# A change to a kernel

A Trainium2 kernel in Tile for eight cores. Each change is traced through the code before it is run; then its result is given, and at the end why.

## The inputs

From the reference program:

~~~python
D_MODEL = 2048
BATCH = 1
SEQ = 256
DEPTH = 2
GRID_W = 64
CTX_LEN = 256
N_MIXERS = 2
EPS = 1e-6
RWKV_HEAD = 64
RWKV_HEADS = D_MODEL // RWKV_HEAD
RWKV_LORA = max(32, int(round(1.8 * D_MODEL ** 0.5 / 32)) * 32)
RWKV_GN_EPS = 64e-5
N_SHIFT_TARGETS = 6
RET_HEADS = 8
RET_QK_HEAD = D_MODEL // RET_HEADS
RET_V_DIM = 2 * D_MODEL
RET_V_HEAD = RET_V_DIM // RET_HEADS
RET_IN_DIM = 2 * D_MODEL + 2 * RET_V_DIM
RET_CHUNK = 64
ROPE_BASE = 10000.0
N_RWKV_LAYERS = (DEPTH + N_MIXERS - 1) // N_MIXERS
N_RET_LAYERS = DEPTH // N_MIXERS
kernel_name = "hybrid_rwkv7_retention_dit_trunk"
F32 = jnp.float32
_first_inputs = setup_float32
~~~

The reference program's inputs, by name, type and shape, before any split over the cores:

~~~text
x: bfloat16 [1, 256, 2048]
c: bfloat16 [1, 2048]
ctx: bfloat16 [1, 256, 2048]
c_ctx: bfloat16 [2048]
ada_w: bfloat16 [2, 2048, 6144]
ada_b: bfloat16 [2, 6144]
norm_g: bfloat16 [2, 2048]
rk_mix: bfloat16 [1, 6, 2048]
rk_w_in: bfloat16 [1, 4, 2048, 2048]
rk_w0: bfloat16 [1, 2, 2048]
rk_w1: bfloat16 [1, 2, 2048, 96]
rk_w2: bfloat16 [1, 2, 96, 2048]
rk_a0: bfloat16 [1, 2, 2048]
rk_a1: bfloat16 [1, 2, 2048, 96]
rk_a2: bfloat16 [1, 2, 96, 2048]
rk_k_k: bfloat16 [1, 2048]
rk_k_a: bfloat16 [1, 2048]
rk_r_k: bfloat16 [1, 32, 64]
rk_ln_g: bfloat16 [1, 2048]
rk_ln_b: bfloat16 [1, 2048]
rk_w_out: bfloat16 [1, 2048, 2048]
rt_w_in: bfloat16 [1, 2048, 12288]
rt_decay_logit: bfloat16 [1, 2, 8]
rt_gn_g: bfloat16 [1, 4096]
rt_w_out: bfloat16 [1, 4096, 2048]
final_g: bfloat16 [2048]
~~~

## The kernel

This version passes the check below. Parts that the changes do not touch are left out, as marked.

~~~python
import contextlib
import math
import numpy as np
from concourse import mybir
import concourse.bass as bass
BF = mybir.dt.bfloat16
F16 = mybir.dt.float16
F32 = mybir.dt.float32
AF = mybir.ActivationFunctionType
OP = mybir.AluOpType
AX = mybir.AxisListType
P = 128
C8 = ("core_a", "core_b", "hbm")
GRP = [list(range(8))]
# ... lines 15 to 34 left out
    same = (s // 64) == (t // 64)
# ... lines 36 to 59 left out
def kernel(tc, ins, outs):
    nc = tc.nc
    V, S, PL, T = nc.vector, nc.scalar, nc.gpsimd, nc.tensor
# ... lines 63 to 77 left out
    sb = tc.alloc_tile_pool(name="sb", bufs=1)
    pp = tc.alloc_tile_pool(name="pp", bufs=1, space=bass.MemoryType.PSUM)
    dp = sb
    def psA():
        return pp.tile([P, 512], F32, tag="pa", bufs=3, name="psa")
    def psB():
        return pp.tile([P, 512], F32, tag="pb", bufs=5, name="psb")
    def psBh(dt):
        return pp.tile([P, 1024], dt, tag="pb", bufs=5, name="psbh")
    def psX():
        return psB()
    def w4(shape, dt=BF):
        return sb.tile(shape, dt, tag="w4", bufs=8, name="w4")
    def q4(shape, dt):
        return sb.tile(shape, dt, tag="q4", bufs=6, name="q4")
    clk = [0.0]
    def mm_(out_, **k):
        clk[0] += 0.016 + 0.47e-3 * math.prod(out_.shape[1:])
        return tc.keep_in_program_order(T.matmul(out_, **k))
# ... lines 97 to 99 left out
    flags, held = {}, {}
    CAP = {"pre": 1, "st2": 1, "T": 2}
    def setf(f, lat=0.0):
        flags[f] = clk[0] + lat
    def unlock(l):
        held[l] -= 1
    def run(*gens):
        live = [[g_, 0.0, None] for g_ in gens]
        while live:
            pick, best = None, None
            for st in live:
                c_ = st[2]
                if c_ is None:
                    t_ = st[1]
                elif c_[0] == "w":
                    if c_[1] not in flags:
                        continue
                    t_ = max(st[1], flags[c_[1]])
                else:
                    if held.get(c_[1], 0) >= CAP[c_[1]]:
                        continue
                    t_ = st[1]
                if t_ <= clk[0]:
                    pick = st
                    break
                if best is None or t_ < best[0]:
                    best = (t_, st)
            if pick is None:
                assert best is not None, "streams are stuck"
                clk[0], pick = best
            if pick[2] is not None and pick[2][0] == "l":
                held[pick[2][1]] = held.get(pick[2][1], 0) + 1
            pick[2] = None
            r_ = next(pick[0], "end")
            if r_ == "end":
                live = [st for st in live if st is not pick]
            elif isinstance(r_, tuple):
                pick[2] = r_
            else:
                pick[1] = clk[0] + (r_ or 0.0)
# ... lines 140 to 143 left out
    def pl_ts(*a, **k):
        return tc.keep_in_program_order(PL.tensor_scalar(*a, **k))
    idb = sb.tile([P, P], BF, name="idb")
# ... lines 147 to 209 left out
        S.activation(o_, t, AF.Sqrt, scale=mul, bias=eps[add][0:n_])
# ... lines 211 to 226 left out
        ps = psBh(BF)
# ... lines 228 to 242 left out
        for l, th in keys:
# ... lines 244 to 253 left out
    cc0 = stack0.enter_context(tc.collective(replica_groups=GRP, shared_outs=[ada0[:], lora[0:96], ada1[:]], sems=3))
    hT = sb.tile([P, 16, 512], F16, tag="hT", bufs=1, name="hT")
    ssq = sb.tile([P, 4], F32, name="ssq")
    dgs = sb.tile([P, 4, P], F16, tag="be", bufs=2, name="dgs")
# ... lines 258 to 272 left out
    def xdiag(n):
        ac_(ssq[:, n : n + 1], ssq[:, n : n + 1], AF.Sqrt, scale=1.0 / 2048, bias=eps[1e-6][:])
        V.reciprocal(ssq[:, n : n + 1], ssq[:, n : n + 1])
        V.tensor_scalar(dgs[:, n, :], idh[:], ssq[:, n : n + 1], None, op0=OP.mult)
    def xtrans(g, k2):
        ps = psB()
        for i in range(2):
            kt = k2 * 2 + i
            for n in range(2):
                mm_(ps[:, (i * 2 + n) * P : (i * 2 + n + 1) * P], lhsT=xt[g * 2 + n][:, kt * P : (kt + 1) * P], rhs=dgs[:, g * 2 + n, :], start=True, stop=True)
        evac(hT[:, 2 * k2 : 2 * k2 + 2, g * 256 : (g + 1) * 256], ps[:].rearrange("p (k t) -> p k t", k=2))
    def bcast0(sem, o_, i_, rep_):
        inc = cc0.remote_dma_broadcast_einops(o_, i_, remote_sem=cc0.sems[sem], repeat=rep_)
# ... lines 286 to 297 left out
    inc0 = bcast0(0, ada0[:].rearrange("p r a v -> p r (a v)"), adao[:, 0:4, :].rearrange("p a v -> p (a v)"), "R p f -> S p R f")
    win = {}
    def load_win(j, ws=None):
        win[j] = []
        for h in range(2):
            w = ws[h] if ws else w4([P, 8, 256])
            nc.sync.dma_start(out=w[:], in_=ins["rk_w_in"][0, j].rearrange("(k p) n -> p k n", p=P)[:, 8 * h : 8 * h + 8, :])
            win[j].append(w)
    win1 = [w4([P, 8, 256]) for _ in range(2)]
# ... lines 307 to 315 left out
    lt0 = sb.tile([P, 512], F16, name="lt0")
# ... lines 317 to 319 left out
    for i, (nm, bn_) in enumerate((("rk_w2", "rk_w0"), ("rk_a2", "rk_a0"))):
        nc.sync.dma_start(out=w2t[0:96, i * 2 : i * 2 + 2, :], in_=ins[nm][0].rearrange("d r n -> r d n"))
        nc.sync.dma_start(out=w2t[96:97, i * 2 : i * 2 + 2, :], in_=ins[bn_][0:1])
    for i, nm in enumerate(("rk_k_k", "rk_k_a", "rk_r_k", "rk_ln_g", "rk_ln_b")):
# ... lines 324 to 329 left out
    cc0.wait_inc(cc0.sems[0], inc0, acquire=[ada0[:]])
    G0, S0 = mk_gs("0", colB[:, 0:16], ada0[:, :, 0:2, :], ada0[:, :, 2:4, :])
    for kt in range(16):
        hh = hT[:, kt, 0:256]
        if kt % 8 in (1, 3, 6):
            ac_(hh, hh, AF.Identity, scale=G0[:, kt, 0:1], bias=S0[:, kt, 0:1])
        elif kt % 8 == 4:
            pl_ts(hh, hh, G0[:, kt, 0:1], S0[:, kt, 0:1], op0=OP.mult, op1=OP.add)
        else:
            tc.keep_in_program_order(V.tensor_scalar(hh, hh, G0[:, kt, 0:1], S0[:, kt, 0:1], op0=OP.mult, op1=OP.add))
    for k2 in range(8):
        ps = psB()
        for i in range(2):
            kt = k2 * 2 + i
            for n in range(2):
                mm_(ps[:, (i * 2 + n) * P : (i * 2 + n + 1) * P], lhsT=xt[2 + n][:, kt * P : (kt + 1) * P], rhs=dgs[:, 2 + n, :], start=True, stop=True)
        for i in range(2):
            kt = k2 * 2 + i
            hh = hT[:, kt, 256:512]
            pi = ps[:, i * 256 : i * 256 + 256]
            if i == 0:
                V.tensor_scalar(hh, pi, G0[:, kt, 1:2], S0[:, kt, 1:2], op0=OP.mult, op1=OP.add)
            else:
                S.activation(hh, pi, AF.Identity, scale=G0[:, kt, 1:2], bias=S0[:, kt, 1:2])
    ac_(ldum[:], eps[1e-6][:], AF.Tanh)
    dxT = sb.tile([P, 16, 512], F16, tag="dxT", bufs=1, name="dxT")
    SUB = OP.subtract
    def neg(k0, k1, sl):
        V.tensor_scalar(dxT[:, k0:k1, sl], hT[:, k0:k1, sl], -1.0, None, op0=OP.mult)
    def diff(k0, k1, dst0, src0, ln):
        e = pl_tt if dst0 < 256 and k0 in (4, 8) else V.tensor_tensor
        e(dxT[:, k0:k1, dst0 : dst0 + ln], hT[:, k0:k1, src0 : src0 + ln], hT[:, k0:k1, dst0 : dst0 + ln], op=SUB)
    diff(0, 4, 1, 0, 255)
    neg(0, 4, slice(0, 1))
    diff(4, 8, 1, 0, 255)
    neg(4, 8, slice(0, 1))
    diff(8, 12, 0, 1, 255)
    neg(8, 12, slice(255, 256))
    diff(12, 16, 0, 1, 255)
    neg(12, 16, slice(255, 256))
    diff(0, 4, 257, 256, 255)
    neg(0, 4, slice(256, 512, 64))
    diff(4, 8, 256, 257, 255)
    neg(4, 8, slice(319, 512, 64))
    diff(8, 12, 320, 256, 192)
    neg(8, 12, slice(256, 320))
    diff(12, 16, 256, 320, 192)
    neg(12, 16, slice(448, 512))
    def mixcol(j, kt):
        return colA[:, 32 + j * 16 + kt : 33 + j * 16 + kt]
    def project(j, done, pool=(0, 1, 2, 3)):
        def mix(b4):
            t = q4([P, 4, 512], F16)
            if j >= 2:
                kt = b4 * 4
                for i in range(2):
                    S.activation(t[:, i, :], dxT[:, kt + i, :], AF.Copy, scale=mixcol(j, kt + i))
                for i in range(2, 4):
                    pl_ts(t[:, i, :], dxT[:, kt + i, :], mixcol(j, kt + i), 0.0, op0=OP.mult, op1=OP.add)
                V.tensor_tensor(t[:, 0:3], t[:, 0:3], hT[:, kt : kt + 3, :], op=OP.add)
                pl_tt(t[:, 3, :], t[:, 3, :], hT[:, kt + 3, :], op=OP.add)
                return t
            for i in range(4):
                kt = b4 * 4 + i
                if i == 0 or (i == 3 and (b4 % 2 or b4 not in pool)):
                    V.tensor_scalar(t[:, i, :], dxT[:, kt, :], mixcol(j, kt), None, op0=OP.mult)
                elif i == 1 or b4 not in pool:
                    S.activation(t[:, i, :], dxT[:, kt, :], AF.Copy, scale=mixcol(j, kt))
                else:
                    pl_ts(t[:, i, :], dxT[:, kt, :], mixcol(j, kt), 0.0, op0=OP.mult, op1=OP.add)
            V.tensor_tensor(t[:], t[:], hT[:, b4 * 4 : b4 * 4 + 4, :], op=OP.add)
            return t
        nxt = mix(0)
        yield
        pa = [psA(), psA()]
        for b4 in range(4):
            xm, nxt = nxt, (mix(b4 + 1) if b4 < 3 else None)
            for i in range(4):
                kt = b4 * 4 + i
                for n in range(4):
                    mm_(pa[n // 2][:, (n % 2) * 256 : (n % 2) * 256 + 256], lhsT=xm[:, i, n * P : (n + 1) * P], rhs=win[j][kt // 8][:, kt % 8, :], start=(kt == 0 and n % 2 == 0), stop=(kt == 15 and n % 2 == 1))
                if kt == 15:
                    done(pa)
                yield
    def tok(dt, name, extra=(), **kw):
        return sb.tile([P, 4, *extra, 256], dt, name=name, **kw)
    k_t = tok(F16, "k_t", tag="k_t", bufs=1)
    kk = tok(F16, "kk", tag="kk", bufs=1)
    nkk = tok(F16, "nkk", tag="nkk", bufs=1)
    nrm = sb.tile([P, 16], F32, name="nrm")
    def done_k(pk):
# ... lines 421 to 430 left out
        ac_(ldum[:], eps[1e-6][:], AF.Tanh)
# ... lines 432 to 436 left out
    r_t = tok(F16, "r_t", tag="r_t", bufs=1)
# ... lines 438 to 441 left out
    def done_v(pv_):
        for h in range(2):
            vh = v_t[:, 2 * h : 2 * h + 2, :].rearrange("p n c -> p (n c)")
            S.copy(vh, pv_[h][:])
            vm = sb.tile([P, 8], F32, tag="bsum", bufs=2, name="vm")
            V.reduce_sum(vm[:], pv_[h][:].rearrange("p (g c) -> p g c", c=64), axis=AX.X)
            V.scalar_tensor_tensor(
# ... lines 449 to 459 stand in the diff
        pl_tt(rr, kds[:, ns, :], r_t[:, ns, :], op=OP.mult)
        pl_tt(rr, rr, bc[:, 2:3, :].to_broadcast([P, 2, 256]), op=OP.mult)
        bsum = sb.tile([P, 8], F32, tag="bsum", bufs=2, name="bsum")
        V.reduce_sum(bsum[:], rr.rearrange("p n (h c) -> p (n h) c", c=64), axis=AX.X)
        yield 4.0
        pl_tt(rr.rearrange("p n (h c) -> p (n h) c", c=64), v_t[:, ns, :].rearrange("p n (h c) -> p (n h) c", c=64), bcl(bsum[:], 64), op=OP.mult)
        pl_tt(rr, rr, bc[:, 4:5, :].to_broadcast([P, 2, 256]), op=OP.add)
    def gated(h):
        ns = slice(2 * h, 2 * h + 2)
        V.tensor_tensor(ad_s[:, ns, :], ad_s[:, ns, :], lg_s[:, ns, :], op=OP.mult)
        V.tensor_tensor(lg_s[:, ns, :], lg_s[:, ns, :], bc[:, 3:4, :].to_broadcast([P, 2, 256]), op=OP.mult)
    gk, gr = project(1, done_k, (3,)), project(0, done_r, ())
    next(gk)
    hm = sb.tile([P, 16, 2, 32], F16, tag="GM0", bufs=1, name="hm")
    dm = sb.tile([P, 16, 2, 32], F16, tag="GM1", bufs=1, name="dm")
    xls = []
    for g in range(2):
        S.copy(hm[:, :, g, :], hT[:, :, bass.ds(pid * 32 + g * 256, 32)])
        S.copy(dm[:, :, g, :], dxT[:, :, bass.ds(pid * 32 + g * 256, 32)])
    lo = sb.tile([96, 4, 64], F16, name="lo")
    psl = psB()
    for i in range(2):
        xl = sb.tile([P, 16, 64], F16, tag=f"GM{2 + i}", bufs=1, name="xl")
        xls.append(xl)
        (pl_tt if i else V.tensor_tensor)(xl[:], dm[:].rearrange("p k g t -> p k (g t)"), bcl(colA[:, 32 + (4 + i) * 16 : 48 + (4 + i) * 16], 64), op=OP.mult)
        (pl_tt if i else V.tensor_tensor)(xl[:], xl[:], hm[:].rearrange("p k g t -> p k (g t)"), op=OP.add)
    for _ in range(10):
        next(gk)
    for i in range(2):
        for d in range(2):
            x = i * 2 + d
            for kt in range(16):
                mm_(psl[0:96, x * 64 : x * 64 + 64], lhsT=w1t[x][:, kt, :], rhs=xls[i][:, kt, :], start=(kt == 0), stop=(kt == 15))
    next(gr)
    S.activation(lo[:, 0:2, :], psl[0:96, 0:128].rearrange("p (x t) -> p x t", t=64), AF.Tanh)
    ac_(ldum[:], eps[1e-6][:], AF.Sqrt)
    V.tensor_copy(lo[:, 2:4, :], psl[0:96, 128:256].rearrange("p (x t) -> p x t", t=64))
    incl = bcast0(1, lora[0:96].rearrange("p x g t -> p (x g) t"), lo[:].rearrange("p x (g t) -> p (x g) t", g=2), "R p x t -> S p x (R t)")
    win2 = [w4([P, 8, 256]) for _ in range(2)]
# ... lines 499 to 506 left out
    for _ in gk:
        pass
    cc0.wait_inc(cc0.sems[1], incl, acquire=[lora[0:96]])
    tc.keep_in_program_order(V.tensor_scalar(bc[:, 2:5, :], bc[:, 2:5, :], 0.5, None, op0=OP.mult))
    hka = sb.tile([P, 256], F16, name="hka")
    omka = sb.tile([P, 256], F16, name="omka")
    tc.keep_in_program_order(V.tensor_scalar(hka[:], bc[:, 1, :], 0.5, None, op0=OP.mult))
    tc.keep_in_program_order(V.tensor_scalar(omka[:], bc[:, 1, :], -0.5, 1.0, op0=OP.mult, op1=OP.add))
# ... lines 515 to 524 left out
    GM = [sb.tile([P, 8, 2, P], BF, name=f"GM{n}") for n in range(4)]
# ... lines 526 to 528 left out
    NT = [GM[n][:, :, 0, 0:64] for n in range(4)]
    MK = [GM[n][:, :, 1, 0:64] for n in range(4)]
    RB = [GM[n][:, :, 0, 64:128] for n in range(4)]
    RK = [GM[n][:, :, 1, 64:128] for n in range(4)]
# ... lines 533 to 537 left out
    def pre(n):
        lsl = (n // 2, slice((n % 2) * P, (n % 2) * P + P))
        pw, pa_ = psB(), psB()
        for d in range(2):
            mm_(pw[:, d * 256 : d * 256 + 256], lhsT=lora[:, d, lsl[0], lsl[1]], rhs=w2t[:, d, :], start=True, stop=True)
        tw = sb.tile([P, 2, 256], F16, tag="tw", bufs=2, name="tw")
        S.activation(tw[:].rearrange("p d c -> p (d c)"), pw[:], AF.Tanh, scale=0.5)
        for d in range(2):
            mm_(pa_[:, d * 256 : d * 256 + 256], lhsT=lora[:, 2 + d, lsl[0], lsl[1]], rhs=w2t[:, 2 + d, :], start=True, stop=True)
        ta = sb.tile([P, 2, 256], F16, tag="a_", bufs=3, name="ta")
        S.activation(ta[:].rearrange("p d c -> p (d c)"), pa_[:], AF.Tanh, scale=0.5)
        yield 1.3 if n else 3.5
        bn = sb.tile([P, 2, 256], F16, tag="a_", bufs=3, name="bn")
        V.scalar_tensor_tensor(bn[:], ta[:], 1.0, b2(nkk[:, n, :]), op0=OP.add, op1=OP.mult)
        kd = sb.tile([P, 2, 256], F16, tag="a_", bufs=3, name="kd")
        V.tensor_tensor(kd[:], ta[:], b2(hka[:]), op=OP.mult)
        V.tensor_tensor(kd[:], kd[:], b2(omka[:]), op=OP.add)
        V.tensor_tensor(kd[:], kd[:], b2(k_t[:, n, :]), op=OP.mult)
        pl_tt(kds[:, n, :], kd[:, 0, :], kd[:, 1, :], op=OP.add)
        pss = []
        for i, (mf, mr) in enumerate(((LE, GE), (LT, GT), (GT, LT))):
            ps = psB()
            mm_(ps[:, 0:256], lhsT=mf, rhs=tw[:, 0, :], start=True, stop=True)
            mm_(ps[:, 256:512], lhsT=mr, rhs=tw[:, 1, :], start=True, stop=True)
            pss.append(ps)
        psw = psB()
        for d in range(2):
            for ct in range(2):
                mm_(psw[:, (d * 2 + ct) * 2 : (d * 2 + ct) * 2 + 2], lhsT=tw[:, d, ct * P : (ct + 1) * P], rhs=CIND, start=True, stop=True)
        S.activation(WC[:, :, n, :], psw[:, 0:8].rearrange("p (a q) -> p a q", q=2), AF.Exp, scale=-hc, bias=hc64[:])
        yield 0.3
        def ex(i, sg_, tg="eb", bufs=4):
            e = sb.tile([P, 2, 256], BF, tag=tg, bufs=bufs, name=tg)
            for d in range(2):
                S.activation(e[:, d, :], pss[i][:, d * 256 : d * 256 + 256], AF.Exp, scale=sg_ * hc, bias=cbias[:, (0 if sg_ > 0 else 1), 2 * i + d : 2 * i + d + 1])
# ... lines 573 to 575 left out
        al, be, ka = tmp("al"), tmp("be"), tmp("ka")
# ... lines 577 to 588 left out
    def st2(n):
        epl, be, ka, tmp = PRE[n]
# ... lines 591 to 594 left out
        for dst, pair in ((tB, (be, ka)), (tA[n], (al, ro))):
            ps = psBh(BF)
            for dc in range(4):
                for k3 in range(2):
                    tp_(ps[:, (dc * 2 + k3) * P : (dc * 2 + k3 + 1) * P], pair[k3][:, dc // 2, (dc % 2) * P : (dc % 2 + 1) * P], idb[:])
            S.copy(dst[:].rearrange("p a b t -> p (a b t)"), ps[:])
            yield 0.5
        for d in range(2):
            mask = (MASKF if d == 0 else MASKR).unsqueeze(1).to_broadcast([P, 4, P])
            ps2 = [psX(), psX()]
            for ct in range(2):
                for bk in range(2):
                    for hh in range(2):
                        for q in range(2):
                            mm_(
# ... lines 610 to 615 left out
            for hh in range(2):
                u0 = (d * 2 + hh) * 2
                V.tensor_tensor(
                    GM[n][:, u0 : u0 + 2].rearrange("p c b t -> p (c b) t"), ps2[hh][:, 0:512].rearrange("p (x t) -> p x t", t=P), mask, op=OP.mult
                )
            yield 0.2
    def umm(ps, lhs, rhs):
        for u in range(8):
            for q in range(2):
                qs = slice(q * 64, q * 64 + 64)
                mm_(ps[qs, u * 64 : u * 64 + 64], lhsT=lhs(u, qs), rhs=rhs(u, qs), start=True, stop=True)
# ... lines 627 to 633 left out
        return sb.tile([P, 8, 64], BF, tag=nm, bufs=3, name=nm)
    def v8(ps):
        return ps[:, 0:512].rearrange("p (u t) -> p u t", u=8)
    def tlev_a(n, i, nl):
        ps = psX()
        umm(ps, lambda u, qs: nl[qs, u, :], lambda u, qs: Tm[n][qs, u, :])
        Y = sb.tile([P, 8, 64], BF, tag="Y", bufs=4, name="Y")
        V.tensor_tensor(Y[:], v8(ps), I8, op=OP.add)
# ... lines 642 to 655 left out
    def csl(hh, ct):
        return slice(ct * P + hh * 64, ct * P + hh * 64 + 64)
# ... lines 658 to 660 left out
    def mm_hk(lhs, rhs):
        ps = [psB(), psB()]
        for d, hh, ct, q in UQ:
            qs = slice(q * 64, q * 64 + 64)
            po = ps[q][hh * 64 : hh * 64 + 64, (d * 2 + ct) * 64 : (d * 2 + ct) * 64 + 64]
            pairs = list(zip(lhs(d, hh, ct, qs), rhs(d, hh, ct, qs)))
            for i_, (l_, r_) in enumerate(pairs):
                mm_(po, lhsT=l_, rhs=r_, start=(i_ == 0), stop=(i_ == len(pairs) - 1))
        return [p_[:, 0:256].rearrange("p (a t) -> p a t", a=4) for p_ in ps]
    Ahs, DWs = {}, {}
    def st_ah(n):
        ps = psX()
        for d, hh, ct, q in UQ:
            qs = slice(q * 64, q * 64 + 64)
            u = uix(d, hh, ct)
            mm_(ps[qs, u * 64 : u * 64 + 64], lhsT=TR[n][qs, u, :], rhs=ALS[n][qs, d, csl(hh, ct)], start=True, stop=True)
        Ahs[n] = sb.tile([P, 8, 64], BF, tag="Y", bufs=4, name="Ah")
        S.copy(Ahs[n][:], v8(ps))
        DWs[n] = sb.tile([P, 4, 2, 64], F16, tag="nl", bufs=4, name="DW")
        pl_tt(DWs[n][:], I64.unsqueeze(1).unsqueeze(1).to_broadcast([P, 4, 2, 64]), bcl(WC[:, :, n, :], 64), op=OP.mult)
    def st_p(n):
        pm = mm_hk(lambda d, hh, ct, qs: (Ahs[n][qs, uix(d, hh, ct), :],), lambda d, hh, ct, qs: (bep[qs, n, d, csl(hh, ct)],))
        for q in range(2):
            V.tensor_tensor(PT[n][:, :, q, :], pm[q], DWs[n][:, :, q, :], op=OP.add)
    def st_r(n):
        pr = mm_hk(lambda d, hh, ct, qs: (Ahs[n][qs, uix(d, hh, ct), :],), lambda d, hh, ct, qs: (RB[n][qs, uix(d, hh, ct), :],))
        for q in range(2):
            rt = tA[n][:, :, 1, q * 64 : q * 64 + 64]
            V.tensor_tensor(rt, pr[q], rt, op=OP.add)
    v_t = tok(F16, "v_t", tag="v_t", bufs=1)
    vc = tok(F16, "vc")
    lg_s, ad_s = q4([P, 4, 256], F32), q4([P, 4, 256], F32)
    xoTs = []
    def ada_gen():
        for l, th in ((0, 2), (1, 0), (1, 1), (1, 2)):
            w = adaw[l, th]
            ps = psB()
            for t2 in range(2):
                for kt in range(16):
                    mm_(
                        ps[:, t2 * 2 : t2 * 2 + 2], lhsT=w[kt // 8][:, kt % 8, t2 * P : (t2 + 1) * P], rhs=silc[:, kt, :], start=(kt == 0), stop=(kt == 15)
                    )
            i0 = (l * 3 + th) * 2
            V.tensor_tensor(
                adao[:, i0 : i0 + 2, :], ps[:, 0:4].rearrange("p (t v) -> p t v", v=2), bcl(colB[:, 64 + i0 // 2 : 71 + i0 // 2 : 6], 2), op=OP.add
            )
            yield
        ps = psBh(BF)
        for kt in range(16):
            tp_(ps[:, kt * 64 : kt * 64 + 64], xo[:, kt * P : (kt + 1) * P], idb[0:64, 0:64])
# ... lines 711 to 717 stand in the diff
    def ada_bcast(inc):
        cc0.wait_inc(cc0.sems[2], inc, acquire=[ada1[:]])
        stack0.close()
        V.tensor_copy(gate0[:].rearrange("p (r t) v -> p r t v", t=2), ada1[:, :, 0:2, :])
        V.tensor_copy(gate1[:].rearrange("p (r t) v -> p r t v", t=2), ada1[:, :, 6:8, :])
        gsv[:] = mk_gs("1", colB[:, 16:32], ada1[:, :, 2:4, :], ada1[:, :, 4:6, :])
    def vsl(qs, n, hh, ct):
# ... lines 725 to 727 left out
        ps = psX()
# ... lines 729 to 731 left out
        ps = psX()
# ... lines 733 to 741 left out
    def tgen(n):
# ... lines 743 to 745 left out
        ps = psX()
        umm(ps, lambda u, qs: nl[qs, u, :], lambda u, qs: I64b[qs, :])
        V.tensor_tensor(Tm[n][:], v8(ps), I8, op=OP.add)
        V.tensor_tensor(Tt[n][:], nl[:], I8, op=OP.add)
# ... lines 750 to 758 left out
    PT = [sb.tile([P, 4, 2, 64], F16, name=f"PT{n}") for n in range(4)]
    Gs = {}
    def post(pair):
        if pair[0] == 0:
            g01 = q4([P, 2, 4, 2, 64], F32)
# ... lines 764 to 775 left out
        setf(f"tx{pair[0]}", 0.5)
# ... lines 777 to 784 left out
    def scan(s0, s1):
        for s in range(s0, s1):
            for d in range(2):
                c = s if d == 0 else (3 - s if s < 4 else 11 - s)
                n, q = c // 2, c % 2
                Sn = sb.tile([P, 2, 64], BF, name=f"S{d}_{s + 1}")
# ... lines 791 to 793 left out
                else:
                    ps = psB()
                    for ct in range(2):
                        for hh in range(2):
                            hs = slice(hh * 64, hh * 64 + 64)
                            mm_(ps[hs, ct * 64 : ct * 64 + 64], lhsT=PT[n][hs, d * 2 + ct, q, :], rhs=Sst[d][s][hs, ct, :], start=True, stop=True)
                    V.tensor_tensor(Sn[:], ps[:, 0:128].rearrange("p (a t) -> p a t", a=2), G_, op=OP.add)
# ... lines 801 to 803 left out
    def st_o1(n):
        h = n // 2
        if po1[h] is None:
            po1[h] = psA()
        for ct in range(2):
            for hh in range(2):
                for q in range(2):
                    qs = slice(q * 64, q * 64 + 64)
                    c0 = (n % 2) * 256 + (ct * 2 + hh) * 64
                    po = po1[h][qs, c0 : c0 + 64]
                    for d in range(2):
                        mm_(po, lhsT=RK[n][qs, uix(d, hh, ct), :], rhs=vsl(qs, n, hh, ct), start=(d == 0), stop=False)
                        mm_(po, lhsT=RB[n][qs, uix(d, hh, ct), :], rhs=TX[n][qs, uix(d, hh, ct), :], start=False, stop=(d == 1))
# ... lines 817 to 823 stand in the diff
        for n in pair:
            st_o1(n)
            yield 0.1
        setf(f"side{pair[0]}", 1.0)
    yT = sb.tile([P, 2, 512], BF, tag="yT", bufs=1, name="yT")
    hv = [{}, {}]
    def o_pso(h):
        pso = hv[h]["pso"] = [psB(), psB()]
        for n2 in range(2):
            n = 2 * h + n2
            for q in range(2):
                c = n * 2 + q
                qs = slice(q * 64, q * 64 + 64)
                for ct in range(2):
                    for hh in range(2):
                        hs = slice(hh * 64, hh * 64 + 64)
                        seq = [(d, s) for d, s in ((0, c), (1, 3 - c if c < 4 else 11 - c)) if s > 0]
                        for i, (d, s) in enumerate(seq):
                            mm_(
# ... lines 843 to 848 left out
    def o_a(h):
        oc = hv[h]["oc"] = sb.tile([P, 4, 2, 64], F32, tag="ee", bufs=3, name="oc")
# ... lines 851 to 854 left out
        V.tensor_tensor(hv[h]["of"], hv[h]["of"], po1[h][:], op=OP.add)
# ... lines 856 to 858 left out
    def o_d(h):
        va = hv[h]["va"] = sb.tile([P, 8], F32, tag="va", bufs=2, name="va")
        V.reduce_sum(va[:], hv[h]["sq"][:], axis=AX.X)
        ac_(va[:], va[:], AF.Sqrt, scale=1.0 / 64, bias=eps[64e-5][:])
    def o_d2(h):
        lg = lg_s[:, 2 * h : 2 * h + 2, :].rearrange("p n c -> p (n c)")
        V.tensor_tensor(hv[h]["of"], hv[h]["of"], lg, op=OP.mult)
# ... lines 866 to 869 left out
    def o_f(h):
        yb = sb.tile([P, 512], BF, tag="eb", bufs=4, name="yb")
        V.tensor_tensor(yb[:], hv[h]["of"], ad_s[:, 2 * h : 2 * h + 2, :].rearrange("p n c -> p (n c)"), op=OP.add)
        ps = psBh(BF)
        for ct in range(2):
            for n2 in range(2):
                tp_(ps[:, (ct * 2 + n2) * P : (ct * 2 + n2 + 1) * P], yb[:, n2 * 256 + ct * P : n2 * 256 + (ct + 1) * P], idb[:])
# ... lines 877 to 898 left out
    def front(n, prev):
        yield ("l", "pre")
        if prev is not None:
            yield ("w", f"st2{prev}")
        for l_ in pre(n):
            yield l_
        unlock("pre")
        setf(f"pre{n}", 2.0)
        yield ("w", "r")
        yield ("w", f"pre{n}")
        yield ("l", "st2")
        for l_ in st2(n):
            yield l_
        unlock("st2")
        setf(f"st2{n}")
        yield 0.9
        yield ("l", "T")
        for l_ in tgen(n):
            yield l_
        unlock("T")
        setf(f"T{n}")
    def s_r():
        for _ in gr:
            yield 0
        setf("r", 0.8)
    def s_v():
        yield ("w", "r")
        for _ in gv:
            yield 0.3
        setf("v", 0.8)
    def s_ada():
        yield ("w", "v")
# ... lines 931 to 949 stand in the diff
        yield ("w", f"pre{2 * h + 1}")
        yield ("w", "T0")
# ... lines 952 to 958 stand in the diff
    dmk = sb.tile([P, 4, 256], F16, name="dmk")
    wo, wq, wk, wv, wg, wro = [], [], [], [], [], []
    def s_dmk():
        yield ("w", "T0")
        DIFF = lt0[:]
        l16 = sb.tile([P, 1], F32, name="l16")
        PL.memset(l16[:], -math.log(16.0))
        tc.keep_in_program_order(V.tensor_scalar(l256[:], l256[:], -math.log(16.0), None, op0=OP.add))
        d2 = sb.tile([P, 512], F32, tag="ee", bufs=3, name="d2")
        d3 = sb.tile([P, 512], F32, tag="ee", bufs=3, name="d3")
        ac_(d2[:], DIFF, AF.Exp, scale=lgs[:, 0:1], bias=l256[:, 0:1])
        ac_(d3[:], DIFF, AF.Exp, scale=lneg[:, 1:2], bias=l256[:, 1:2])
        dmc = dmk[:, 0:2, :].rearrange("p a b -> p (a b)")
        dml = dmk[:, 2:4, :].rearrange("p a b -> p (a b)")
        V.tensor_tensor(dmc, d2[:], d3[:], op=OP.add)
        tc.keep_in_program_order(V.tensor_scalar(d2[:], DIFF, 0.0, lgs[:, 0:1], op0=OP.max, op1=OP.mult))
        tc.keep_in_program_order(V.tensor_scalar(d3[:], DIFF, 0.0, lneg[:, 1:2], op0=OP.min, op1=OP.mult))
        V.tensor_tensor(d2[:], d2[:], d3[:], op=OP.add)
        ac_(dml, d2[:], AF.Exp, bias=l16[:])
    def s_loads():
        yield ("w", "pre2")
        yield ("w", "v")
        yield ("w", "ada")
        for ct in range(2):
            w = sb.tile([P, 2048], BF, tag="lora", bufs=1, name="wo") if ct else q4([P, 2048], BF)
            nc.sync.dma_start(out=w[:], in_=ins["rk_w_out"][0].rearrange("(c p) n -> p c n", p=P)[:, ct, :])
            wo.append(w)
        load_qk(wk, 2048)
        load_vg(nc.sync, wv, 4096)
        load_qk(wq, 0)
        setf("loads", 3.0)
    rs1 = sb.tile([P, 2, 32], F32, tag="rowsA", bufs=1, name="rs1")
    def evac_g(o_, i_, sc):
        flip[0] ^= 1
        if flip[0]:
            V.tensor_scalar(o_, i_, sc, None, op0=OP.mult)
        else:
            S.activation(o_, i_, AF.Copy, scale=sc)
    def wout(cc, g):
        for dt in range(16):
            if dt % 2 == 0:
                pa = psA()
            for ct in range(2):
                mm_(
                    pa[:, (dt % 2) * 256 : (dt % 2) * 256 + 256], lhsT=wo[ct][:, dt * P : (dt + 1) * P], rhs=yT[:, ct, g * 256 : (g + 1) * 256], start=(ct == 0), stop=(ct == 1)
                )
            if dt % 2:
                for i in range(2):
                    evac_g(EX['ys'][:, dt - 1 + i, g * 256 : (g + 1) * 256], pa[:, i * 256 : i * 256 + 256], gate0[:, dt - 1 + i, g : g + 1])
                yield
            if dt % 8 == 7:
                c = dt // 8
                cc.remote_dma_broadcast_einops(
                    EX['rec'][:, g, c], EX['ys'][:, 8 * c : 8 * c + 8, g * 256 : (g + 1) * 256], remote_sem=cc.sems[g * 2 + c], rearrange="R p x (S t) -> S p R x t"
                )
    def xnext(cc, g):
        pst = psB()
        sq1 = sb.tile([P, 16, 32], BF, tag="tw", bufs=2, name="sq1")
        h1 = sb.tile([P, 16, 32], F16, tag="a_", bufs=3, name="h1")
        x1g = sb.tile([P, 16, 32], F32, tag="ee", bufs=3, name="x1g")
        pss = []
        for c in range(2):
            ks = slice(8 * c, 8 * c + 8)
            ps = psB()
            pss.append(ps)
            mm_(ps[:, 0:256], lhsT=idb[:], rhs=xoTs[0][:, ks, g * 32 : g * 32 + 32], start=True, stop=False)
            cc.wait_inc(cc.sems[g * 2 + c], 16, acquire=[EX['rec'][:, g, c]])
            for r in range(8):
                mm_(ps[:, 0:256], lhsT=idb[:], rhs=EX['rec'][:, g, c, r], start=False, stop=(r == 7))
            pv = ps[:, 0:256].rearrange("p (x t) -> p x t", t=32)
            S.activation(sq1[:, ks, :], pv, AF.Square, scale=1.0 / math.sqrt(2048.0))
            V.tensor_tensor(x1g[:, ks, :], pv, bcl(gsv[0][:, ks, g], 32), op=OP.mult)
            for kt in range(8 * c, 8 * c + 8):
                mm_(pst[:, 0:32], lhsT=ones[:], rhs=sq1[:, kt, :], start=(kt == 0), stop=(kt == 15))
            yield 0.6
        prsqrt(rs1[:, g, :], pst[:, 0:32], 1.0, 1e-6)
        for c in range(2):
            ks = slice(8 * c, 8 * c + 8)
            V.tensor_tensor(x1g[:, ks, :], x1g[:, ks, :], rs1[:, g, :].unsqueeze(1).to_broadcast([P, 8, 32]), op=OP.mult)
            V.tensor_tensor(h1[:, ks, :], x1g[:, ks, :], bcl(gsv[1][:, ks, g], 32), op=OP.add)
            cc.remote_dma_broadcast_einops(EX['h1T'][g][c][:], h1[:, ks, :], remote_sem=cc.sems[4 + g * 2 + c], repeat="R p x t -> S p x (R t)")
            yield
        if g == 1:
            EX["x1h"] = x1h = sb.tile([P, 2, 16, 32], BF, tag="v_t", bufs=1, name="x1h")
            for c in range(2):
                ks = slice(8 * c, 8 * c + 8)
                pv = pss[c][:, 0:256].rearrange("p (x t) -> p x t", t=32)
                S.copy(x1h[:, 0, ks, :], pv)
                V.tensor_tensor(x1h[:, 1, ks, :], pv, x1h[:, 0, ks, :], op=OP.subtract)
    def hsl(kt, g, a, b):
        return EX['h1T'][g][kt // 8][:, kt % 8, a:b]
    psk, psv = [None, None], [None] * 4
    def ret(g):
        psk[g] = psA()
        psv[2 * g], psv[2 * g + 1] = psB(), psB()
        if g:
            psk.append(psA())
        for kt in range(16):
            st, sp = kt == 0, kt == 15
            for ct in range(2):
                mm_(
                    psk[g][:, ct * 256 : ct * 256 + 256], lhsT=wk[kt // 8][:, kt % 8, ct * P : (ct + 1) * P], rhs=hsl(kt, g, 0, 256), start=(st and ct == 0), stop=(sp and ct == 1)
                )
            for n in range(2):
                mm_(psv[g * 2 + n][:], lhsT=hsl(kt, g, n * P, (n + 1) * P), rhs=wv[kt // 4][:, kt % 4, :], start=st, stop=sp)
            if g:
                for ct in range(2):
                    mm_(
                        psk[2][:, ct * 256 : ct * 256 + 256], lhsT=wq[kt // 8][:, kt % 8, ct * P : (ct + 1) * P], rhs=hsl(kt, g, 0, 256), start=(st and ct == 0), stop=(sp and ct == 1)
                    )
            yield
    cch = {}
    EX = {}
    KV = {}
    def alloc_exchange():
        EX['rec'] = sb.tile([P, 2, 2, 8, 8, 32], BF, tag="hT", bufs=1, name="rec")
        EX['ys'] = sb.tile([P, 16, 512], BF, tag="dxT", bufs=1, name="ys")
        EX['h1T'] = [[sb.tile([P, 8, 256], F16, tag=f"GM{i}", bufs=1, name="h1T") for i in range(2)], [q4([P, 8, 256], F16) for i in range(2)]]
        return EX['rec'], EX['h1T']
    class Late:
        def __getattr__(self, k_):
            return getattr(cch["cc"], k_)
    cc = Late()
    stack = contextlib.ExitStack()
    def open_exchange():
        rec_, h1T_ = alloc_exchange()
        cch["cc"] = stack.enter_context(tc.collective(replica_groups=GRP, shared_outs=[rec_[:]] + [t[:] for hg in h1T_ for t in hg], sems=8))
    def s_a():
        yield ("w", "T0")
        yield ("w", "T1")
        yield ("w", "v")
        for l_ in post((0, 1)):
            yield l_
        for l_ in scan(0, 4):
            yield l_
        setf("scanA")
        yield ("w", "side0")
        yield ("w", "bon0")
        for l_ in outs(0):
            yield l_
        setf("y0")
    def s_x0():
        yield ("w", "y0")
        yield ("w", "loads")
        yield ("w", "ada1")
        open_exchange()
        for _ in wout(cc, 0):
            yield 0
        yield 3.5
        for l_ in xnext(cc, 0):
            yield l_
        setf("h1c", 4.0)
    def s_b():
        yield ("w", "T3")
        yield ("w", "T2")
        for l_ in post((3, 2)):
            yield l_
        yield ("w", "scanA")
        for l_ in scan(4, 7):
            yield l_
        yield ("w", "side3")
        yield ("w", "bon1")
        for l_ in outs(1):
            yield l_
        setf("y1")
    def s_x1():
        yield ("w", "y1")
        for _ in wout(cc, 1):
            yield 0
        yield 3.5
        for l_ in xnext(cc, 1):
            yield l_
    def s_ret():
        yield ("w", "h1c")
        for c in range(2):
            cc.wait_inc(cc.sems[4 + c], 16, acquire=[EX['h1T'][0][c][:]])
        for _ in ret(0):
            yield 0
        KV["k"] = sb.tile([P, 2, 2, 256], F16, tag="kds", bufs=1, name="kT")
        KV["v"] = q4([P, 4, 512], F16)
        S.copy(KV["k"][:, :, 0, :], psk[0][:].rearrange("p (c t) -> p c t", c=2))
# ... lines 1140 to 1146 stand in the diff
    load_vg(nc.sync, wg, 8192)
    for h in range(4):
        w = w4([P, 2048])
        nc.sync.dma_start(out=w[:], in_=ins["rt_w_out"][0].rearrange("(c p) n -> p c n", p=P)[:, h, :])
        wro.append(w)
    lt = q4([P, 512], F16)
    nc.sync.dma_start(out=lt[:], in_=cdram2[:, 512:1024])
    COS, SIN = lt[:, 0:256], lt[:, 256:512]
    gnb = sb.tile([P, 512], BF, tag="be", bufs=2, name="gnb")
    nc.sync.dma_start(out=gnb[:], in_=ins["rt_gn_g"][:, :].to_broadcast([P, 512]))
    qT = sb.tile([P, 2, 256], F16, tag="Tm", bufs=3, name="qT")
    for _ in ret(1):
        pass
    psq = psk[2]
    def rope(dst, a, b):
        ts = [sb.tile([P, 256], F32, tag="nl", bufs=4, name="rp") for _ in range(4)]
# ... lines 1163 to 1167 left out
        V.tensor_tensor(dst(1), ts[2][:], ts[3][:], op=OP.add)
# ... lines 1169 to 1174 left out
    for n in range(2):
        for kt in range(16):
            mm_(psg[n][:], lhsT=hsl(kt, 1, n * P, (n + 1) * P), rhs=wg[kt // 4][:, kt % 4, :], start=(kt == 0), stop=(kt == 15))
        sg = sb.tile([P, 512], F32, tag="ee", bufs=3, name="sg2")
# ... lines 1179 to 1183 left out
    for m2 in range(2):
        ps = psB()
        for i in range(2):
            for kt in range(2):
                mm_(ps[:, i * 256 : i * 256 + 256], lhsT=kT[:, kt, m2, i * P : (i + 1) * P], rhs=qT[:, kt, :], start=(kt == 0), stop=(kt == 1))
        V.tensor_tensor(sm[:, m2 * 2 : m2 * 2 + 2, :], ps[:].rearrange("p (i t) -> p i t", i=2), dmk[:, m2 * 2 : m2 * 2 + 2, :], op=OP.mult)
    y2T = sb.tile([P, 4, 256], BF, tag="kds", bufs=1, name="y2T")
    psos = [psA(), psA()]
    for n in range(2):
        for m in range(4):
            mm_(psos[n][:], lhsT=sm[:, m, n * P : (n + 1) * P], rhs=vv[:, m, :], start=(m == 0), stop=(m == 3))
    for n in range(2):
# ... lines 1196 to 1201 left out
        ps = psBh(BF)
        for c in range(4):
            tp_(ps[:, c * P : (c + 1) * P], y2[:, c * P : (c + 1) * P], idb[:])
        evac(y2T[:, :, n * P : (n + 1) * P], ps[:, 0 : 4 * P].rearrange("p (c t) -> p c t", c=4))
    zr = sb.tile([P, 2, 4096], BF, tag="dxT", bufs=1, name="zr")
    zs = zr[:, 0].rearrange("p (k t) -> p k t", t=256)
    rec2 = zr[:, 1].rearrange("p (c r k t) -> p c r k t", c=2, r=8, k=8)
    fin = sb.tile([P, 2, 8, 256], BF, tag="hT", bufs=1, name="fin")
# ... lines 1210 to 1212 left out
    with tc.collective(replica_groups=GRP, shared_outs=[rec2, fin[:]], sems=4) as cc:
        for c in range(2):
            for d2_ in range(4):
                pa = psA()
                halves = 2 if c == 0 and d2_ == 0 else 1
                w_ = 256 // halves
                for hf in range(halves):
                    for i in range(2):
                        dt = c * 8 + d2_ * 2 + i
                        for ct in range(4):
                            mm_(pa[:, i * 256 + hf * w_ : i * 256 + hf * w_ + w_], lhsT=wro[ct][:, dt * P : (dt + 1) * P], rhs=y2T[:, ct, hf * w_ : hf * w_ + w_], start=(ct == 0), stop=(ct == 3))
                for i in range(2):
                    dt = c * 8 + d2_ * 2 + i
                    evac_g(zs[:, dt, :], pa[:, i * 256 : i * 256 + 256], gate1[:, dt, 1:2])
            cc.remote_dma_broadcast_einops(rec2[:, c], zs[:, 8 * c : 8 * c + 8, :], remote_sem=cc.sems[c], rearrange="R p x (S t) -> S p R x t")
        pst2 = psB()
        pzt = psBh(BF)
        for c in range(2):
            ks = slice(8 * c, 8 * c + 8)
            ps = psB()
            for i in range(2):
                mm_(ps[:, 0:256], lhsT=idb[:], rhs=EX["x1h"][:, i, ks, :], start=(i == 0), stop=False)
            cc.wait_inc(cc.sems[c], 16, acquire=[rec2[:, c]])
            for r in range(8):
                mm_(ps[:, 0:256], lhsT=idb[:], rhs=rec2[:, c, r], start=False, stop=(r == 7))
            pv = ps[:, 0:256].rearrange("p (x t) -> p x t", t=32)
            S.activation(sq2[:, ks, :], pv, AF.Square, scale=1.0 / math.sqrt(2048.0))
            V.tensor_tensor(zf[:, ks, :], pv, bcl(colB[:, 32 + 8 * c : 40 + 8 * c], 32), op=OP.mult)
            for qd in range(4):
                for kt in range(8 * c, 8 * c + 8):
                    mm_(pst2[32 * qd : 32 * qd + 32, 0:1], lhsT=sq2[:, kt, :], rhs=ones[:, 0:1], start=(kt == 0), stop=(kt == 15))
            for kt in range(8 * c, 8 * c + 8):
                qd = kt // 4
                tp_(pzt[32 * qd : 32 * qd + 32, (kt % 4) * P : (kt % 4 + 1) * P], zf[:, kt, :], idb[:])
# ... lines 1247 to 1249 left out
        S.activation(zt[:, 256:512], pzt[:, 256:512], AF.Copy, scale=rs2[:])
        ov = out[0].rearrange("(r t) (q f) -> q t r f", t=32, q=4)
        incs = []
        for c in range(2):
            cs = slice(256 * c, 256 * c + 256)
            incs.append(cc.remote_dma_broadcast_einops(fin[:, c], zt[:, cs], remote_sem=cc.sems[2 + c], repeat="R p f -> S p R f"))
        for c in range(2):
            cc.wait_inc(cc.sems[2 + c], incs[c], acquire=[fin[:, c]])
# ... lines 1258 to 1261 left out
~~~

## The check

Each version is built for the chip and then run in the instruction-level simulator with its race detector on. The run must end, and the outputs must be finite and agree with the reference within bounds. A version can fail by a data race, a semaphore race, a deadlock, NaN or inf, wrong values, a read of memory that it has not written, or a refusal by the build. The simulator fills memory that was never written with NaN and refuses most reads of bytes that still belong to an earlier tile. Tile gives a tile its slot at its first write; tiles of one tag take their slots in the order in which the code first writes them, while other ready work may be reordered; a deadlock over slots is found when the kernel is built. The race detector takes semaphore waits and drains, with what follows from them, as order. Queue order serves between TensorE's matmuls and transposes, except in the row-tile case below; on another engine it does not order a compute instruction's write after an earlier compute instruction's read, whatever the distance. It also counts as data races, when nothing orders them, two engines on one PSUM bank and 32-partition quadrant, reads included; two matmuls from different row tiles of one tiling mode into one bank and quadrant; and two Pool instructions in which different Q7 cores both read or both write the same 16 partitions, the cores being counted from each operand's start partition. A wait on an engine's compute instruction covers its earlier compute instructions. Most reads of SBUF or PSUM bytes last written under another tensor's name are refused, padding included.

## Change 1, to the kernel above

~~~diff
--- before.py
+++ after.py
@@ -449,11 +449,31 @@
                 vc[:, 2 * h : 2 * h + 2, :].rearrange("p n (g c) -> p (n g) c", c=64), bcl(vm[:], 64), -1.0 / 64, pv_[h][:].rearrange("p (g c) -> p g c", c=64), op0=OP.mult, op1=OP.add
             )
     kds = tok(F16, "kds", tag="kds", bufs=1)
-    def done_g(pg):
-        for h in range(2):
-            th = sb.tile([P, 512], F32, tag="ee", bufs=3, name="th")
-            S.activation(th[:], pg[h][:], AF.Tanh, scale=0.5)
-            V.scalar_tensor_tensor(lg_s[:, 2 * h : 2 * h + 2, :].rearrange("p n c -> p (n c)"), th[:], 1.0, pg[h][:], op0=OP.add, op1=OP.mult)
+    def project_g(h):
+        sl = slice(256 * h, 256 * h + 256)
+        def mix(b4):
+            t = q4([P, 4, 512], F16)
+            kt = b4 * 4
+            for i in range(2):
+                S.activation(t[:, i, 0:256], dxT[:, kt + i, sl], AF.Copy, scale=mixcol(3, kt + i))
+            V.tensor_scalar(t[:, 2, 0:256], dxT[:, kt + 2, sl], mixcol(3, kt + 2), None, op0=OP.mult)
+            pl_ts(t[:, 3, 0:256], dxT[:, kt + 3, sl], mixcol(3, kt + 3), 0.0, op0=OP.mult, op1=OP.add)
+            V.tensor_tensor(t[:, :, 0:256], t[:, :, 0:256], hT[:, kt : kt + 4, sl], op=OP.add)
+            return t
+        nxt = mix(0)
+        yield 1.0
+        pg = psA()
+        for b4 in range(4):
+            xm, nxt = nxt, (mix(b4 + 1) if b4 < 3 else None)
+            for i in range(4):
+                kt = b4 * 4 + i
+                for n in range(2):
+                    mm_(pg[:, n * 256 : n * 256 + 256], lhsT=xm[:, i, n * P : (n + 1) * P], rhs=win[3][kt // 8][:, kt % 8, :], start=(kt == 0 and n == 0), stop=(kt == 15 and n == 1))
+                if i % 2:
+                    yield 0
+        th = sb.tile([P, 512], F32, tag="ee", bufs=3, name="th")
+        S.activation(th[:], pg[:], AF.Tanh, scale=0.5)
+        V.scalar_tensor_tensor(lg_s[:, 2 * h : 2 * h + 2, :].rearrange("p n c -> p (n c)"), th[:], 1.0, pg[:], op0=OP.add, op1=OP.mult)
     def bonus(h):
         ns = slice(2 * h, 2 * h + 2)
         rr = ad_s[:, ns, :]
@@ -711,7 +731,7 @@
         xoTs.append(sb.tile([P, 16, 64], BF, name="xoT"))
         S.copy(xoTs[0][:].rearrange("p k t -> p (k t)"), ps[:])
         yield
-    gv, gg = project(2, done_v), project(3, done_g)
+    gv = project(2, done_v)
     gate0 = sb.tile([P, 16, 2], F32, name="gate0")
     gate1 = sb.tile([P, 16, 2], F32, name="gate1")
     gsv = []
@@ -817,7 +837,7 @@
     def side(pair):
         yield ("w", f"tx{pair[0]}")
         if pair[0]:
-            yield ("w", "g")
+            yield ("w", "g1")
         for n in pair:
             st_r(n)
             yield 0.1
@@ -931,19 +951,17 @@
         for i_, _ in enumerate(ada_gen()):
             yield 0.2
             if i_ == 1:
-                yield ("w", "g8")
+                yield ("w", "g0")
         inc = bcast0(2, ada1[:].rearrange("p r a v -> p r (a v)"), adao[:, 4:12, :].rearrange("p a v -> p (a v)"), "R p f -> S p R f")
         setf("ada")
         yield 5.0
         ada_bcast(inc)
         setf("ada1")
-    def s_g():
+    def s_g(h):
         yield ("w", "v")
-        for i_, _ in enumerate(gg):
-            if i_ == 9:
-                setf("g8")
-            yield 0
-        setf("g", 3.0)
+        for l_ in project_g(h):
+            yield l_
+        setf(f"g{h}", 1.5)
     def s_bon(h):
         yield ("w", "v")
         yield ("w", f"pre{2 * h}")
@@ -952,7 +970,7 @@
         yield ("w", "T1")
         for l_ in bonus(h):
             yield l_
-        yield ("w", "g")
+        yield ("w", f"g{h}")
         ac_(ldum[:], eps[1e-6][:], AF.Sqrt)
         gated(h)
         setf(f"bon{h}", 1.0)
@@ -1140,7 +1158,7 @@
         for n in range(2):
             evac(KV["v"][:, n, :], psv[n][:])
     with stack:
-        run(front(0, None), s_r(), front(1, None), s_v(), s_ada(), front(3, 0), front(2, 1), s_dmk(), s_bon(0), s_bon(1), s_a(), side((0, 1)), s_b(), side((3, 2)), s_g(), s_loads(), s_x0(), s_x1(), s_ret())
+        run(front(0, None), s_r(), front(1, None), s_v(), front(3, 0), front(2, 1), s_dmk(), s_bon(0), s_a(), side((0, 1)), s_g(0), s_ada(), s_bon(1), s_b(), side((3, 2)), s_loads(), s_x0(), s_g(1), s_x1(), s_ret())
         for c in range(2):
             cc.wait_inc(cc.sems[6 + c], 16, acquire=[EX['h1T'][1][c][:]])
     kT, vv = KV["k"], KV["v"]
~~~

### Trace

1. The hunks in order.
 - `done_g` goes. `project_g(h)` comes: tag `q4` (6 slots), one `psA` bank in place of two, `win[3]`, half of `hT` and `dxT`, one `ee` tile, half of `lg_s`.
 - `gg` goes; `gv` stays.
 - `side` for pair (3, 2) waits for `g1` instead of `g`.
 - `s_ada` waits for `g0` instead of `g8`; `s_g` takes `h` and sets `g0` or `g1`.
 - `s_bon(h)` waits for `g{h}`.
 - The `run` list moves `s_ada`, `s_bon(1)` and `s_g(0)`, and puts `s_g(1)` after `s_x0()`.

2. Indices of `project_g`. For h=0, `sl` is 0:256; for h=1 it is 256:512. A mix writes `t[:, 0..1, 0:256]` on ScalarE, row 2 on VectorE and row 3 on Pool, then adds `hT[:, kt:kt+4, sl]` over [P,4,256]. The matmul reads `xm[:, i, n*P:(n+1)*P]` for n=0,1, which is columns 0 to 255. Columns 256 to 511 of `t` are never written and never read. Closed by `for n in range(2)`.

3. Values. Trip kt=0 uses `win[3][0][:, 0]`, kt=8 uses `win[3][1][:, 0]`, kt=15 uses `win[3][1][:, 7]`. The mix is dxT·mix + hT, the formula of `project` with j=3. Columns `n*256` of `pg` hold token block 2h+n, and the last line writes `lg_s[:, 2h:2h+2, :]`. `th` is tanh(0.5·x), then (th+1)·x, as in the removed code. `project_g` writes each half once, and `gated(h)` reads only its own half.

4. PSUM flags. `start` is true at kt=0, n=0 only. It clears the bits of the whole 2 KiB bank on four quadrants; n=1, kt=0 then finds its columns clear and overwrites, as the Trainium skill describes for a group without a second `first_mm`. From kt=1 both halves add. 512 fp32 fill one bank exactly. All are full 128-row tiles on one queue, so the accumulation is sound.

5. Operand legality. Pool touches only SBUF. VectorE's `scalar_tensor_tensor` takes `th` from SBUF and `pg` from PSUM, which is one PSUM input. The two-input add starts both inputs at partition 0. `mixcol` is a [P,1] scalar as before. Nothing is refused here.

6. Flags. `v` lets both `s_g` start. `g0` frees `s_ada` and the gating of `bon0`; `g1` frees `bon1` and side 3. `s_x0` needs `y0`, `loads` and `ada1`, which lead back to `g0` and `v`. `y1` needs `g1`. No printed line still waits for `g` or `g8`, and the flag graph has no cycle.

7. PSUM tag `pa`, 3 slots. `done_v` evacuates two; `pg` of half 0 takes the third. `po1[0]` may then stay open until `o_a(0)`, while `pg` of half 1 holds another slot only until its own tanh and multiply. `po1[1]` is written after `g1`, by `yield ("w", "g1")`. At worst `po1[0]`, `pg` 0 and `pg` 1 make 3, and both `pg` finish without needing a fourth. Closed.

8. `q4`, 6 slots. Half 0 needs two at a time (`xm`, `nxt`) and half 1 two. Beside them stand `ad_s` (from `bonus`) and `g01`, with `lg_s` first written at the end of half 0, when half 0 holds one mix. Question: can a post tile wait for a mix whose matmuls come later in program order? That needs all six slots held when the post tile comes. `wo[0]` comes only after `ada`, and `g01` serves the first scan. The overlap is narrow; the lines of `post` that would settle it are left out, so it stays possible, not shown.

9. `w4`, 8 slots. `win[3]` now lives until half 1's kt=15. `load_qk` and `load_vg` may have DMAs emitted before that which wait for its slots. Half 1's matmuls need nothing from those DMAs, so such a wait ends by itself. Question: do the weights of `ada_gen` after `i_ == 1` take `win[3]`'s slots? Then matmuls emitted before half 1 would wait for half 1. In the earlier version `s_ada` stood ahead of `s_g` and resumed about kt=8, with 0.2 between groups, so its last group was emitted before kt=15 had read `win[3][1]`. A load into that slot would already have locked. At most `win[3][0]` could be involved. The allocation of `adaw` is left out.

10. The sharpest question is reuse of `hT` and `dxT`. `open_exchange` puts `rec` on tag `hT` and `ys` on tag `dxT`, one slot each, and `s_x0` stands before `s_g(1)` in the list. If `wout(cc, 0)` were emitted before half 1's mixes, `ys` would wait for the `dxT` readers of half 1. Their `q4` tiles wait for half 1's matmuls, and those are kept in order behind wout's matmuls, which need `psA` slots that the writes to `ys` free. That would be a deadlock.

11. Emission order decides it. `run` takes the first stream whose time has come; `s_g(1)` is ready from `v` on and yields 0, so each moment when the earlier streams sleep goes to it. Each of its 8 steps has 4 matmuls of 256 columns: 4·(0.016+0.120) = 0.55, in all about 4.4 of clock after its first yield of 1.0.

12. `s_x0` must wait for much more. `ada` follows `g0`, and `ada1` comes at least 5.0 after that by `yield 5.0`; `loads` comes 3.0 after its own emission, also behind `ada`; `y0` needs T0, T1, `post`, four scan steps, side 0 with 1.0, `bon0` with 1.0 and `outs(0)`. These are latency chains with yields. `s_b` stops at side 3 without `g1`, and `bon1` stops at `g1`, so the competing streams run dry and half 1 fills the gaps. By this estimate half 1 is emitted before `open_exchange`. The yields inside `post`, `outs` and `scan` are partly left out, so this is likely rather than certain.

13. `ee`, 3 slots: `th` is written and read by the next line, then freed; half 1's `th` only queues behind `d2`, `d3` or `oc`. The `Sqrt` and `Tanh` switches cost table loads, not values.

14. Weighing. Arithmetic, banks, operands and flags hold. The riskiest access is half 1's read of `dxT[:, kt + i, sl]` and `hT` against `rec` and `ys`. It is covered by `yield ("w", "ada1")` together with the long path to `y0`, which should leave `s_g(1)` emitted first. If that estimate is wrong, the failure is a slot deadlock at build. The forecast is a pass, with deadlock as the alternative.

Verdict before the run: it passes the check (chance of passing: 62 in 100).

### Result

The version deadlocked.

~~~text
concourse.bass_interp.DeadlockException: Deadlock detected!
Tile w4_3339 (needed by I-3340, InstDMACopy from kernel.py::912) is waiting for a slot of tag 'w4' (without tag= or offset=, a tile's tag is its name) of pool 'sb' (bufs=8); all of that tag's slots are held by w4_3327, w4_3329, w4_3331, w4_3333, w4_3335, w4_3337, w4_624, w4_626.
Tile psa_3536 (needed by I-3537, InstMatmult from kernel.py::96) is waiting for a slot of tag 'pa' of pool 'pp' (bufs=3); all of that tag's slots are held by psa_3343, psa_3450, psa_3493.
Tile rec_3442 (needed by I-3448, InstRemoteDMABroadcastHostgenTriggerAnt from kernel.py::1103) is waiting for a slot of tag 'hT' of pool 'sb' (bufs=1); all of that tag's slots are held by hT_180.
Tile q4_3447 (needed by I-3448, InstRemoteDMABroadcastHostgenTriggerAnt from kernel.py::1103) is waiting for a slot of tag 'q4' (without tag= or offset=, a tile's tag is its name) of pool 'sb' (bufs=6); all of that tag's slots are held by q4_3323, q4_3344, q4_3412, q4_3446, q4_713, q4_714.
Tile ys_3443 (needed by I-3455, InstTensorScalarPtr from kernel.py::1012) is waiting for a slot of tag 'dxT' of pool 'sb' (bufs=1); all of that tag's slots are held by dxT_442.
If the tiles on a line above must be live at the same time, raise bufs= for their tag or give some of them another tag.
Core 0, ins I-3342, InstDMACopy from kernel.py::912 deadlocked waiting for instruction I-3340, InstDMACopy from kernel.py::912 to start in instruction I-3342
Core 0, ins I-3456, InstActivation from kernel.py::1014 deadlocked waiting for instruction I-3455, InstTensorScalarPtr from kernel.py::1012 to complete in instruction I-3456
Core 0, ins I-3499, InstActivation from kernel.py::1014 deadlocked waiting for instruction I-3498, InstTensorScalarPtr from kernel.py::1012 to complete in instruction I-3499
Core 0, ins I-3538, InstMatmult from kernel.py::96 deadlocked waiting for instruction I-3537, InstMatmult from kernel.py::96 to start in instruction I-3538
[cut]
~~~

## Trying a fix

Step 10 named this fault. Here `ys_3443` waits for `dxT_442`, `rec_3442` for `hT_180`, and `psa_3536` stands behind `psa_3343`, likely half 1's `pg`, plus wout's `psa_3450` and `psa_3493`. A repair must emit all of half 1 before `open_exchange()`; only a flag guarantees it.

~~~diff
--- before.py
+++ after.py
@@ -1120,4 +1120,5 @@
         yield ("w", "loads")
         yield ("w", "ada1")
+        yield ("w", "g1")
         open_exchange()
         for _ in wout(cc, 0):
~~~

`g1` is set only after the last mix, matmul and multiply of half 1 are emitted, so `ys` and `rec` wait only for earlier work. `g1` needs only `v`, so no flag cycle arises. The wait restores the passing order, where all of the gate preceded `y0`. The remaining risk is `q4`: `lg_s`, `ad_s`, `wo[0]`, two mixes and one `post` tile already make six. Wrong values seem unlikely. Chance of passing: 80 in 100.

The patched version passed the check.

The pass confirms that waiting for `g1` removes the deadlock and shows no second fault; the patched version was not run on a chip. The patch cures the fault. It puts all of half 1's matmuls before those of `wout(cc, 0)`, and so before the first exchange. "restores the passing order" is too strong: `g1` must precede `open_exchange()`, not `y0`. "emit all of half 1" is more than the tags `hT` and `dxT` need: no line after the last mix reads them. The `q4` and `w4` waits in the message also involve half 1's mixes and `win[3]`, which its matmuls free. "only a flag guarantees it" is too strong as well: code that runs half 1 to its end before `open_exchange()` would also fix the order. `s_x1` already reaches `g1` through `bon1`.

## Why change 1 failed

A tile that reuses a slot waits for every reader of the old tile, so no such reader may depend on the new tile's users. This follows from Tile's slot rule. Here the program order that `mm_` keeps closes a cycle: `ys` waits for half 1's last reads of `dxT`, the mix tiles of those reads wait for `q4` slots that half 1's matmuls free, and matmuls emitted behind those of `wout` wait for `pa` slots that only the writes to `ys` and half 1's own multiply free. Before the change `s_bon(0)` waited for `g`, set after the whole projection, so `y0` and `s_x0` came after every gate mix. With `g0` in its place, none of `y0`, `loads` and `ada1` implies `g1`.

On a chip. The build stops while the instructions are being ordered, so no program exists and nothing reaches a chip.

The trace in hindsight. Step 10 described the failing cycle; steps 11 and 12 dismissed it with a clock estimate: "By this estimate half 1 is emitted before `open_exchange`". No flag enforced that order, and `run` takes `s_x0` first when both streams are ready, with a `wout` loop that yields 0. Step 6 rightly found no cycle among the flags, but that does not exclude a cycle over slots. It had led `s_x0` back to `g0` and `v`, and did not ask whether `g1` was on the way.

Step 7 is false in "both `pg` finish without needing a fourth": it counted no `pa` tile of `wout`, so its "At worst" count of 3 is false too. Step 8 asked about post tiles and missed the two `q4` tiles of `h1T`. Step 9's "such a wait ends by itself" failed in this run, since half 1 was itself stuck. Step 14 is false where it calls half 1's reads "covered by `yield ("w", "ada1")`" and the path to `y0`: both lead back to `g0`, not to `g1`. The patched version adds the missing flag path.

To carry over. When a completion flag is split into parts, follow every consumer of the old flag to any reuse of a slot that the later part still reads. Where those reads can come to depend on the new tile's users, require an order that the code fixes, such as a flag path, not a time estimate, from the last reader's emission to the first write of the new tile.
